# A change to a kernel

A Trainium2 kernel in Tile. Each change is traced through the code before it is run; then its result is given, and at the end why.

## The inputs

From the reference program:

~~~python
D_MODEL = 1024
BATCH = 1
SEQ = 512
DEPTH = 2
HEAD_DIM = 64
CHUNK = 64
FOX_HEADS = 4
FOX_BLOCK = 128
GLA_HEADS = 4
GLA_LOWRANK = 16
GLA_TAU = 16.0
RET_HEADS = 4
ROPE_THETA = 10000.0
SSD_HEADS = 8
SSD_GROUPS = 2
SSD_STATE = 64
SSD_CONV = 4
SSD_INNER = SSD_HEADS * HEAD_DIM
SSD_CONV_CH = SSD_INNER + 2 * SSD_GROUPS * SSD_STATE
FOX_W = FOX_HEADS * HEAD_DIM
GLA_W = GLA_HEADS * HEAD_DIM
RET_W = RET_HEADS * HEAD_DIM
N_BRANCH = 4
FFN_HIDDEN = ((8 * D_MODEL + 3 * 256 - 1) // (3 * 256)) * 256
NORM_EPS = 1e-6
IN_SPLITS = (FOX_W, FOX_W, FOX_W, FOX_HEADS,
             GLA_W, GLA_W, GLA_W, GLA_LOWRANK, GLA_W,
             RET_W, RET_W, RET_W, RET_W,
             SSD_INNER, SSD_CONV_CH, SSD_HEADS,
             N_BRANCH * D_MODEL)
N_IN = sum(IN_SPLITS)
kernel_name = 'hybrid_fox_gla_ret_ssd_trunk'
~~~

The reference program's inputs, by name, type and shape:

~~~text
x: float32 [1, 512, 1024]
positions: int32 [1, 512]
ln1: float32 [2, 1024]
ln2: float32 [2, 1024]
w_in: float32 [2, 1024, 8220]
fox_bf: float32 [2, 4]
fox_qn: float32 [2, 64]
fox_kn: float32 [2, 64]
gla_w2: float32 [2, 16, 256]
gla_b: float32 [2, 256]
gla_norm: float32 [2, 64]
ret_norm: float32 [2, 64]
ssd_conv_w: float32 [2, 4, 768]
ssd_conv_b: float32 [2, 768]
ssd_dt_bias: float32 [2, 8]
ssd_a_log: float32 [2, 8]
ssd_d: float32 [2, 8]
ssd_norm: float32 [2, 512]
w_up_a: float32 [2, 256, 1024]
w_up_b: float32 [2, 256, 1024]
w_up_c: float32 [2, 256, 1024]
w_up_d: float32 [2, 512, 1024]
w_out: float32 [2, 1024, 1024]
w_ffn_in: float32 [2, 1024, 5632]
w_ffn_out: float32 [2, 2816, 1024]
~~~

## The kernel

This version passes the check below. Parts that the changes do not touch are left out, as marked.

~~~python
import math
from contextlib import ExitStack
import numpy as np
import concourse.bass as bass
import concourse.tile as tile
from concourse import mybir
from concourse._compat import with_exitstack
F32 = mybir.dt.float32
F32R = mybir.dt.float32r
I32 = mybir.dt.int32
AF = mybir.ActivationFunctionType
ALU = mybir.AluOpType
AX = mybir.AxisListType
PSUM = bass.MemoryType.PSUM
P = 128
S = 512
D = 1024
KD = D // P
NB = S // P
FFN = 2816
NF = FFN // P
DEPTH = 2
NH = 4
EPS = 1e-6
BIG = -3.0e38
C_FQ, C_FK, C_FV, C_FF = 0, 256, 512, 768
C_GQ, C_GK, C_GV, C_GLR, C_GR = 772, 1028, 1284, 1540, 1556
C_RQ, C_RK, C_RV, C_RG = 1812, 2068, 2324, 2580
C_Z, C_X, C_DT, C_G = 2836, 3348, 4116, 4124
SLAB = 8
AHEAD = 2
WARM = 11
TILE = 5.2
LAG = 1
PACE = (4.5, 5.0, 5.0, 7.5)
WIDE = 256 + 28
PARTS = (6, 6, 6, 4)
PLAIN = 2
FRONT = 26 * 8 + 24 + 2 * 16 + 32 * 8 + 80 + 64 + 2 * PLAIN * KD
BLOCKS = FRONT + NF * KD
TOKEN = (10, 11, 12, 25, 26, 41, 42)
SLABS = DEPTH * BLOCKS // SLAB
HK = KD // 2
H = S // 2
QUADS = DEPTH * (NF - PLAIN) // 2 * 4
LOGG = np.log(1.0 - 2.0 ** (-5.0 - np.arange(NH, dtype=np.float64)))
def _const_parts():
    i = np.arange(P)
    same = (i[:, None] // 64) == (i[None, :] // 64)
    up = (i[:, None] <= i[None, :]).astype(np.float64)
    perm = np.zeros((P, P))
    for m in range(P):
        if m % 64 < 32:
            perm[m + 32, m] = -1.0
        else:
            perm[m - 32, m] = 1.0
    dret = np.zeros((P, NH, P))
    rel = i[None, :] - i[:, None]
    for h in range(NH):
        dret[:, h, :] = np.where(rel >= 0, np.exp(np.maximum(rel, 0) * LOGG[h]), 0.0) * 0.125
    qdec = np.zeros((P, 2, P))
    for j in range(2):
        for half in range(2):
            qdec[64 * half:64 * half + 64, j, :] = np.exp((i + 1.0) * LOGG[2 * j + half])[None, :]
    kdec = np.exp((P - 1.0 - i)[:, None] * LOGG[None, :]) * 0.125
    inv = (10000.0 ** (-np.arange(32) / 32.0))[i % 32][:, None]
    sgn = np.repeat(np.array([-1.0] * 4 + [1.0] * 8)[None, :], P, 0)
    one = np.ones((P, 1))
    exact = [
        ("uo", np.concatenate([up, np.ones((P, P))], 1)),
        ("lst", (i[:, None] > i[None, :]).astype(np.float64)),
        ("bones", same.astype(np.float64)),
        ("ubd", up * same),
        ("perm", perm),
        ("sel8", ((i[:, None] % 8 == np.arange(8)[None]) & (i[:, None] < 64)).astype(np.float64)),
        ("sel4", ((i[:, None] % 4 == np.arange(4)[None]) & (i[:, None] % 32 < 16) & (i[:, None] < 64)).astype(np.float64)),
    ]
    return exact, [
        ("ident", np.eye(P)),
        ("dret", dret.reshape(P, -1)),
        ("qdec", qdec.reshape(P, -1)),
        ("kdec", kdec),
        ("inv", inv),
        ("sgn", sgn),
        ("blk8", (i[:, None] // 8 == np.arange(4)[None]).astype(np.float64)),
        ("blk4", (i[:, None] // 4 == np.arange(4)[None]).astype(np.float64)),
        ("eps", one * EPS),
        ("one", one),
        ("hpi", one * (math.pi / 2)),
    ]
def _layout(parts):
    off, at = {}, 0
    for n, w in parts:
        off[n] = (at, w)
        at += w
    return off, at
EXACT_OFF, EXACT_N = _layout([(n, a.shape[1]) for n, a in _const_parts()[0]])
CONST_OFF, CONST_N = _layout([(n, a.shape[1]) for n, a in _const_parts()[1]])
PAR_OFF, PAR_N = _layout([
    ("ln1", 8), ("ln2", 8), ("fqn", 1), ("fkn", 1), ("gn", 1), ("rn", 1), ("sn", 4),
    ("cw", 24), ("cb", 6), ("dsk", 4), ("b12", 12), ("alog", 8), ("w2", 256),
])
def _bits8(v):
    m, e = math.frexp(v)
    return math.ldexp(math.floor(m * 256) / 256, e)
def _two_pi_parts():
    r, out = 2 * math.pi, []
    for _ in range(3):
        c = _bits8(r)
        out.append(c)
        r -= c
    return out + [float(np.float32(r))]
@with_exitstack
def trunk(ctx: ExitStack, tc: tile.TileContext, keys, qkeys, xin, pos, wst, wsq, par, ext, cst, out):
    nc = tc.nc
    V, A, G, T = nc.vector, nc.scalar, nc.gpsimd, nc.tensor
    cp = ctx.enter_context(tc.tile_pool(name="cp", bufs=1))
    gap = [ctx.enter_context(tc.tile_pool(name="gap0", bufs=1))]
    wp = ctx.enter_context(tc.tile_pool(name="wp", bufs=3))
    gap.append(ctx.enter_context(tc.tile_pool(name="gap1", bufs=1)))
    bp = ctx.enter_context(tc.tile_pool(name="bp", bufs=1))
    np_ = ctx.enter_context(tc.tile_pool(name="np", bufs=4))
    sp = ctx.enter_context(tc.tile_pool(name="sp", bufs=3))
    pm = ctx.enter_context(tc.tile_pool(name="pm", bufs=4, space=PSUM))
    px = ctx.enter_context(tc.tile_pool(name="px", bufs=4, space=PSUM))
    uid = [0]
    def nm(s):
        uid[0] += 1
        return f"{s}{uid[0]}"
    def pad(pool, n):
        pool.tile([P, n // 4], F32, tag=nm("pad"), name=nm("pad"))
    def piece(tag, shift=0):
        t = wp.tile([P, SLAB * P + 64], F32R, tag=tag, name=nm(tag))
        return t[:, shift:shift + SLAB * P]
    pools = {}
    def phase(**bufs):
        if not pools:
            for g, n in zip(gap, (64, 256)):
                if n:
                    pad(g, n)
        st = ExitStack()
        pad(st.enter_context(tc.tile_pool(name=nm("gap"), bufs=1)), 128 if "fp" in bufs else 64)
        for n, b in bufs.items():
            pools[n] = st.enter_context(tc.tile_pool(name=nm(n), bufs=b, reuse_waits="tile"))
        return st
    def mixers():
        return phase(gp=2, vp=2, bd=1, tp=33)
    def TT(dtype=F32):
        return pools["tp"].tile([P, S], dtype, tag="t", name=nm("t"))
    def NT(dtype=F32):
        return np_.tile([P, S], dtype, tag="n", name=nm("n"))
    def FT(shape, dtype=F32):
        return pools["fp"].tile(shape, dtype, tag="f", name=nm("f"))
    def MM():
        return pm.tile([P, S], F32, tag="mm", name=nm("mm"))
    def MX():
        return px.tile([P, S], F32, tag="mx", name=nm("mx"))
    def SM(shape, tag, bufs=None):
        return sp.tile(shape, F32, tag=tag, name=nm(tag), bufs=bufs)
    def chunked(ap, n=NB):
        return ap.rearrange("p (c t) -> p c t", c=n)
    def mm(o, l, r, start, stop):
        T.matmul(o, lhsT=l, rhs=r, start=start, stop=stop, skip_group_check=True)
    def mm3(o, l, r, start, stop):
        (lh, ll), (rh, rl) = l, r
        mm(o, lh, rh, start, False)
        mm(o, lh, rl, False, False)
        mm(o, ll, rh, False, stop)
    def mm2(o, l, r, start, stop):
        pairs = [(a, r) for a in l] if isinstance(l, tuple) else [(l, b) for b in r]
        for i, (a, b) in enumerate(pairs):
            mm(o, a, b, start and i == 0, stop and i == 1)
    def split(src, hi, lo):
        A.copy(out=hi, in_=src)
        V.tensor_tensor(out=lo, in0=src, in1=hi.bitcast(F32), op=ALU.subtract)
        return hi, lo
    def split_tile(t):
        return split(t, TT(F32R), TT(F32R))
    def split_small(t, shape, tag):
        return split(t, sp.tile(shape, F32R, tag=tag + "h", name=nm(tag), bufs=1), sp.tile(shape, F32R, tag=tag + "l", name=nm(tag), bufs=1))
    seen = {"set": None, "last": None}
    def order(a, b):
        tc.add_manual_dep(a.ins, b.ins.name, mybir.DependencyInfo(mybir.DependencyClass.NoSync, mybir.DependencyReason.DATA), reason="table")
    def act(out, in_, func, **kw):
        want = {AF.Ln: "natural_log_exp_and_others", AF.Exp: "natural_log_exp_and_others", AF.Silu: "silu_and_others", AF.Sin: "silu_and_others", AF.Sigmoid: "sigmoid_and_others"}.get(func)
        pre = None
        if want and want != seen["set"]:
            pre = A.preload_act_table_set(want)
            if seen["last"] is not None:
                order(pre, seen["last"])
            seen["set"] = want
            seen["pre"] = pre
        i = A.activation(out=out, in_=in_, func=func, **kw)
        if want:
            order(i, seen["pre"])
            seen["last"] = i
        return i
    raw, ready = [], []
    cap = [SLABS]
    def load():
        n = len(raw)
        if n < SLABS:
            t = wp.tile([P, SLAB * P], F32, tag="wr", name=nm("wr"), bufs=2)
            for h in halves(n):
                nc.sync.dma_start(out=t[:, h], in_=wst[n][:, h])
            raw.append(t)
    def halves(n):
        w = SLAB * P
        return [slice(0, w // 2), slice(w // 2, w)] if n < 2 else [slice(0, w)]
    def convert():
        n = len(ready)
        if n < SLABS:
            far = n % (BLOCKS // SLAB) in TOKEN
            hi, lo = (piece("wh", 16), piece("wl", 48)) if far else (piece("wh"), piece("wl"))
            for h in halves(n):
                split(raw[n][:, h], hi[:, h], lo[:, h])
            ready.append((hi, lo))
            raw[n] = None
    def ahead(n):
        while len(ready) < min(SLABS, cap[0], n):
            if len(raw) == len(ready):
                load()
            convert()
    def block(*key, width=1):
        n = len(keys)
        if n % SLAB == 0:
            ahead(n // SLAB + AHEAD)
            if n // SLAB:
                ready[n // SLAB - 1] = None
        for i in range(width):
            keys.append(key[:-1] + (key[-1] + i * P,))
        i = n % SLAB
        hi, lo = ready[n // SLAB]
        sl = slice(i * P, (i + width) * P)
        return hi[:, sl], lo[:, sl]
    def wide(l, k):
        if k % 3 == 0:
            n = len(keys)
            assert n % SLAB == 0
            ahead(n // SLAB + AHEAD)
            keys.extend([("wide", l, k, 0)] * SLAB)
        hi, lo = ready[len(keys) // SLAB - 1]
        assert (len(keys) // SLAB - 1) % (BLOCKS // SLAB) in TOKEN
        sl = slice((k % 3) * WIDE, (k % 3 + 1) * WIDE)
        return hi[:, sl], lo[:, sl]
    scope = mixers()
    x = cp.tile([P, KD, S], F32, name="x")
    pr = cp.tile([P, DEPTH, PAR_N], F32, name="pr")
# ... lines 249 to 257 left out
    cs = cp.tile([P, CONST_N], F32, name="cs")
    cr = cp.tile([P, EXACT_N], F32R, name="cr")
    posi = []
    def constants():
        for o in range(0, EXACT_N, S):
            w = min(S, EXACT_N - o)
            t = TT()
            nc.scalar.dma_start(out=t[:, :w], in_=ext[:, o:o + w])
            G.tensor_copy(out=cr[:, o:o + w], in_=t[:, :w])
        nc.scalar.dma_start(out=cs, in_=cst)
        posi.append(TT(I32))
        nc.scalar.dma_start(out=posi[0], in_=pos)
        nc.scalar.dma_start(out=pr[:, 1:], in_=par[:, 1:])
    warm = TT()
    G.memset(warm, 0.0)
    wps = MM()
    for _ in range(WARM):
        mm(wps[:, :P], warm[:, :P], warm[:, :P], True, True)
    def C(n):
        o, w = CONST_OFF[n]
        return cs[:, o:o + w]
    def R(n):
        o, w = EXACT_OFF[n]
        return cr[:, o:o + w]
    ident = C("ident")
    lst, bones, ubd, perm, uo = (R(n) for n in ("lst", "bones", "ubd", "perm", "uo"))
    sel8 = R("sel8").rearrange("p (g r) -> p r g", g=2)
    sel4 = R("sel4")
    U, ones = uo[:, :P], uo[:, P:2 * P]
    Uf = U.bitcast(F32)
    dret = C("dret").rearrange("p (h t) -> p h t", h=NH)
    qdec = C("qdec").rearrange("p (h t) -> p h t", h=2)
    kdec = C("kdec")
    eps, one, hpi = C("eps"), C("one"), C("hpi")
    cosT = cp.tile([P, S], F32, name="cosT")
    sinT = cp.tile([P, S], F32, name="sinT")
    def rotary():
        ang = TT()
        V.tensor_copy(out=ang, in_=posi.pop())
        V.tensor_scalar(out=ang, in0=ang, scalar1=C("inv"), scalar2=None, op0=ALU.mult)
        n = TT()
        V.tensor_scalar(out=n, in0=ang, scalar1=1.0 / (2 * math.pi), scalar2=12582912.0, op0=ALU.mult, op1=ALU.add)
        V.tensor_scalar(out=n, in0=n, scalar1=-12582912.0, scalar2=None, op0=ALU.add)
        for c in _two_pi_parts():
            V.scalar_tensor_tensor(out=ang, in0=n, scalar=-c, in1=ang, op0=ALU.mult, op1=ALU.add)
        V.tensor_scalar(out=ang, in0=ang, scalar1=3.1415925, scalar2=-3.1415925, op0=ALU.min, op1=ALU.max)
        act(out=sinT, in_=ang, func=AF.Sin)
        act(out=n, in_=ang, func=AF.Abs)
        act(out=cosT, in_=n, func=AF.Sin, scale=-1.0, bias=hpi)
    def newton(r, total, width, a=None):
        a = TT() if a is None else a
        V.scalar_tensor_tensor(out=a, in0=total, scalar=width * EPS, in1=r, op0=ALU.add, op1=ALU.mult)
        V.scalar_tensor_tensor(out=a, in0=a, scalar=-0.5 / width, in1=r, op0=ALU.mult, op1=ALU.mult)
        V.scalar_tensor_tensor(out=r, in0=a, scalar=1.5, in1=r, op0=ALU.add, op1=ALU.mult)
    def rstd_of(total, width):
        r = NT()
        act(out=r, in_=total, func=AF.Ln, scale=1.0 / width, bias=eps)
        act(out=r, in_=r, func=AF.Exp, scale=-0.5)
        newton(r, total, width, NT())
        return r
    class Norm:
        def __init__(self, gain, shift=0):
            self.gain = gain
            self.hi, self.lo = (self.room(t, shift) for t in ("xh", "xl"))
            self.part = []
        def room(self, tag, shift):
            t = bp.tile([P, KD * S + P // 2], F32R, tag=tag, name=nm(tag))
            return t[:, shift:shift + KD * S].rearrange("p (k s) -> p k s", k=KD)
        def __getitem__(self, k):
            return self.hi[:, k], self.lo[:, k]
        def feed(self, k, squares=True):
            g = self.gain[:, k:k + 1]
            act(out=self.hi[:, k], in_=x[:, k], func=AF.Copy, scale=g)
            V.scalar_tensor_tensor(out=self.lo[:, k], in0=x[:, k], scalar=g, in1=self.hi[:, k].bitcast(F32), op0=ALU.mult, op1=ALU.subtract)
            if squares:
                self.square(k)
        def square(self, k):
            last = k == KD - 1
            sq = NT()
            act(out=sq, in_=x[:, k], func=AF.Square)
            if k < 2:
                self.part.append(sq)
            else:
                e = G if k % 2 else V
                e.tensor_tensor(out=self.part[k % 2], in0=self.part[k % 2], in1=sq, op=ALU.add)
            if last:
                V.tensor_tensor(out=self.part[0], in0=self.part[0], in1=self.part[1], op=ALU.add)
                self.sum = self.part[0]
        def rstd(self, tokens=False):
            ps = MM()
            mm2(ps, ones, split(self.sum, NT(F32R), NT(F32R)), True, True)
            if tokens:
                pt = MM()
# ... lines 351 to 353 left out
            if tokens:
                self.rt = SM([P, NB], "rt", 1)
                act(out=self.rt, in_=pt[:, :NB], func=AF.Ln, scale=1.0 / D, bias=eps)
                act(out=self.rt, in_=self.rt, func=AF.Exp, scale=-0.5)
                newton(self.rt, pt[:, :NB], D, SM([P, NB], "rta", 1))
    def group(name, l, cols, src, nk, hook=None):
        ps = [MX() for _ in cols]
        for k in range(nk):
            if hook and k == 4:
                hook()
            for i, c in enumerate(cols):
                mm3(ps[i], block(name, l, k, c), src[k], k == 0, k == nk - 1)
        return ps
    def proj(name, l, c, src, nk):
        ps = MM()
        for k in range(nk):
            mm3(ps, block(name, l, k, c), src[k], k == 0, k == nk - 1)
        return ps
    def layer(l, n1, scope):
        sbd = pools["bd"].tile([P, 7, 2, P], F32, name=nm("sbd"))
# ... lines 374 to 376 left out
        def PR(n):
            o, w = PAR_OFF[n]
            return pr[:, l, o:o + w]
        fill = []
        owed = [0.0]
        def pull(us):
            owed[0] += us
            while owed[0] > 0 and fill:
                cost, f = fill.pop(0)
                f()
                owed[0] -= cost
        def drain(gen, us):
            for want in gen:
                pull(us * (1 if want is None else want))
        def mix(a, b):
            n = max(len(a), len(b))
            return [t for i in range(n) for l_ in (a, b) for t in l_[i:i + 1]]
        xs = [None] * 6
        sz = [None] * 4
        cw, cb = PR("cw"), PR("cb")
        def conv(i, src):
            c = TT()
            V.tensor_scalar(out=c, in0=src, scalar1=cw[:, 18 + i:19 + i], scalar2=cb[:, i:i + 1], op0=ALU.mult, op1=ALU.add)
            for d in (1, 2, 3):
                kk = 3 - d
                V.scalar_tensor_tensor(out=c[:, d:], in0=src[:, :S - d], scalar=cw[:, kk * 6 + i:kk * 6 + i + 1], in1=c[:, d:], op0=ALU.mult, op1=ALU.add)
            act(out=c, in_=c, func=AF.Silu)
            xs[i] = c
        def scaled(ps, scale=None):
            t = TT()
            if scale is None:
                V.tensor_tensor(out=t, in0=ps, in1=n1.r, op=ALU.mult)
            else:
                V.scalar_tensor_tensor(out=t, in0=ps, scalar=scale, in1=n1.r, op0=ALU.mult, op1=ALU.mult)
            return t
        def first():
            for k in range(KD):
                n1.square(k)
            constants()
# ... lines 416 to 426 left out
        def keep(dst, i, c, scale=None):
            def go():
                dst[i] = scaled(proj("w_in", l, c, n1, KD), scale)
            return TILE, go
        def tokmajor(dst, c, stacked=False):
            st = {}
            def go(half):
                def f():
                    if half == 0:
                        if not stacked:
                            dst.append(vp.tile([P, NB, 256], F32, tag="v", name=nm("v")))
# ... lines 438 to 460 left out
        gv = [vp.tile([P, NB, 256], F32, tag="v", name=nm("v"))]
# ... lines 462 to 469 left out
        for tb in range(NB):
# ... lines 471 to 473 left out
            act(out=gv[0][:, tb], in_=pw[tb][:, :256], func=AF.Copy, scale=rt)
        sg = C("sgn").unsqueeze(1).broadcast_to([P, NB, 12])
        V.tensor_tensor(out=v12, in0=v12, in1=sg, op=ALU.mult)
        e12 = SM([P, NB, 12], "e12", 1)
        act(out=e12, in_=v12, func=AF.Abs)
        act(out=e12, in_=e12, func=AF.Exp, scale=-1.0)
        z12 = SM([P, NB, 12], "z12", 1)
        V.tensor_scalar(out=z12, in0=e12, scalar1=2.0, scalar2=None, op0=ALU.add)
        V.reciprocal(out=z12, in_=z12)
        V.tensor_tensor(out=z12, in0=z12, in1=e12, op=ALU.mult)
        V.tensor_tensor(out=e12, in0=z12, in1=z12, op=ALU.mult)
        acc = SM([P, NB, 12], "acc12", 1)
        V.tensor_scalar(out=acc, in0=e12, scalar1=2.0 / 17, scalar2=None, op0=ALU.mult)
        for d in (15, 13, 11, 9, 7, 5, 3):
            V.scalar_tensor_tensor(out=acc, in0=acc, scalar=2.0 / d, in1=e12, op0=ALU.add, op1=ALU.mult)
        V.scalar_tensor_tensor(out=acc, in0=acc, scalar=2.0, in1=z12, op0=ALU.add, op1=ALU.mult)
        s12 = SM([P, NB, 12], "s12", 1)
        V.scalar_tensor_tensor(out=s12, in0=v12, scalar=0.0, in1=acc, op0=ALU.max, op1=ALU.add)
        lf = SM([P, NB, 4], "lf", 1)
        V.tensor_scalar(out=lf, in0=s12[:, :, :4], scalar1=-1.0, scalar2=None, op0=ALU.mult)
        dt = s12[:, :, 4:]
        ea = SM([P, 8], "ea", 1)
        act(out=ea, in_=PR("alog"), func=AF.Exp)
        dta = SM([P, NB, 8], "dta", 1)
        V.scalar_tensor_tensor(out=dta, in0=dt, scalar=-1.0, in1=ea.unsqueeze(1).broadcast_to([P, NB, 8]), op0=ALU.mult, op1=ALU.mult)
        glrT = sp.tile([96, S], F32R, tag="glrT", name=nm("glrT"), bufs=1)
        G.memset(glrT.bitcast(F32), 1.0)
        w2 = sp.tile([96, 256], F32R, tag="w2", name=nm("w2"), bufs=1)
        A.copy(out=w2, in_=PR("w2")[:96])
        V.tensor_tensor(out=w2[64:], in0=PR("w2")[64:96], in1=w2[64:].bitcast(F32), op=ALU.subtract)
        ps = MX()
        for tb in range(NB):
            T.transpose(ps[:16, tb * P:(tb + 1) * P], glr[:, tb], ident)
        A.copy(out=glrT[:16], in_=ps[:16])
        V.tensor_tensor(out=glrT[32:48], in0=ps[:16], in1=glrT[:16].bitcast(F32), op=ALU.subtract)
        A.copy(out=glrT[64:80], in_=ps[:16])
        lfp = SM([P, NB, 4], "lfp", 1)
        V.memset(lfp[:, 0], 0.0)
        for tb in range(1, NB):
            V.tensor_tensor(out=lfp[:, tb], in0=lfp[:, tb - 1], in1=lf[:, tb - 1], op=ALU.add)
        dts = split_small(dta, [P, NB, 8], "dts")
        def stacked_rows(ps, n, blocks):
            t, r = TT(), TT(F32R)
            if n < 32:
                V.memset(t[:32], 0.0)
            V.tensor_tensor(out=chunked(t[:n]), in0=ps[:n, :P].unsqueeze(1).broadcast_to([n, NB, P]), in1=C(blocks)[:n].unsqueeze(2).broadcast_to([n, NB, P]), op=ALU.mult)
            G.memset(r[64:].bitcast(F32), 0.0)
            A.copy(out=r[:32], in_=t[:32])
            V.tensor_tensor(out=r[32:64], in0=t[:32], in1=r[:32].bitcast(F32), op=ALU.subtract)
            return r
        def headnorm(pos_, gain, gates_, res):
            sq = []
            for po in pos_:
                t = TT()
                act(out=t, in_=po, func=AF.Square)
                sq.append(split_tile(t))
            yield
            pn, r = [], []
            for q in sq:
                ps = MX()
                mm2(ps, bones, q, True, True)
                pn.append(ps)
            yield
            for ps in pn:
                t = TT()
                act(out=t, in_=ps, func=AF.Ln, scale=1.0 / 64, bias=eps)
                r.append(t)
            for j, t in enumerate(r):
                act(out=t, in_=t, func=AF.Exp, scale=-0.5)
                newton(t, pn[j], 64)
                V.scalar_tensor_tensor(out=t, in0=pos_[j], scalar=gain, in1=t, op0=ALU.mult, op1=ALU.mult)
# ... lines 545 to 547 left out
        def ssd():
            Bt, Ct = xs[4], xs[5]
            pw = MX()
            dflat = tuple(t.rearrange("p c h -> p (c h)") for t in dts)
            mm2(pw[:, :32], lst, dflat, True, True)
            mm2(pw[:, 32:64], ones, dflat, True, True)
            wend = SM([P, NB, 8], "wend", 1)
            act(out=wend.rearrange("p c h -> p (c h)"), in_=pw[:, :32], func=AF.Exp)
            dec = SM([P, NB, 4], "dec", 1)
            ptot = pw[:, 32:64].rearrange("p (c g r) -> p c g r", c=NB, g=2)
            for g in range(2):
                act(out=dec[64 * g:64 * g + 64], in_=ptot[64 * g:64 * g + 64, :, g], func=AF.Exp)
            cbm = []
            pcb = [MX(), MX()]
            for c in range(NB):
                ts = slice(c * P, (c + 1) * P)
                for g in range(2):
                    gs = slice(64 * g, 64 * g + 64)
                    mm(pcb[g][:, ts], Bt[gs, ts], Ct[gs, ts], True, True)
            for ps in pcb:
                t = TT()
                V.tensor_tensor(out=chunked(t), in0=chunked(ps), in1=Uf.unsqueeze(1).broadcast_to([P, NB, P]), op=ALU.mult)
                cbm.append(t)
            yield
            ps = MX()
            for c in range(NB):
                T.transpose(ps[:, c * P:(c + 1) * P], Bt[:, c * P:(c + 1) * P], ident)
            btok = TT()
            A.copy(out=btok, in_=ps)
            ps = MX()
            mm(ps[:32, :P], dta.rearrange("p c h -> p (c h)"), Uf, True, True)
            rows = stacked_rows(ps, 32, "blk8")
            sel = TT(F32R)
            G.tensor_copy(out=sel.rearrange("p (r g n) -> p r g n", r=4, g=2), in_=sel8.unsqueeze(3).broadcast_to([P, 4, 2, 64]))
            xdt, xdw = [], []
            for c in range(NB):
                ps = MX()
                for i in range(4):
                    T.transpose(ps[:, i * P:(i + 1) * P], xs[i][:, c * P:(c + 1) * P], ident)
                t = TT()
                V.tensor_tensor(out=chunked(t, 8), in0=chunked(ps, 8), in1=dt[:, c].unsqueeze(2).broadcast_to([P, 8, 64]), op=ALU.mult)
                xdt.append(t)
                if c < NB - 1:
                    w = TT()
                    G.tensor_tensor(out=chunked(w, 8), in0=chunked(t, 8), in1=wend[:, c].unsqueeze(2).broadcast_to([P, 8, 64]), op=ALU.mult)
                    xdw.append(w)
                if c % 2:
                    yield
            hst = [None] * NB
            hp = [TT(), TT()]
            prev = None
            for c in range(NB - 1):
                ps = MX()
                for g in range(2):
                    gs = slice(64 * g, 64 * g + 64)
                    mm(ps[gs, :256], btok[:, c * P + 64 * g:c * P + 64 * g + 64], xdw[c][:, g * 256:(g + 1) * 256], True, True)
                t = hp[c // 2][:, (c % 2) * 256:(c % 2 + 1) * 256]
                if prev is None:
                    V.tensor_copy(out=t, in_=ps[:, :256])
                else:
                    V.tensor_tensor(out=chunked(t, 4), in0=chunked(prev, 4), in1=dec[:, c].unsqueeze(2).broadcast_to([P, 4, 64]), op=ALU.mult)
                    V.tensor_tensor(out=t, in0=t, in1=ps[:, :256], op=ALU.add)
                prev = t
                hst[c + 1] = t
            ce = []
            for r in range(4):
                ps = MX()
                mm(ps[:, P:], sel[:, r * P:(r + 1) * P], rows[:, P:], True, True)
                t = TT()
                act(out=t[:, P:], in_=ps[:, P:], func=AF.Exp)
                G.tensor_tensor(out=t[:, P:], in0=t[:, P:], in1=Ct[:, P:], op=ALU.mult)
                ce.append(t)
                if r % 2:
                    yield
            for i in range(4):
                yd[i] = TT()
            def spread(hf, g):
                us = []
                for cc in range(2):
                    c = 2 * hf + cc
                    u = []
                    for e, src in zip((V, G), dts):
                        t = TT(F32R)
                        e.tensor_tensor(out=chunked(t), in0=Uf.unsqueeze(1).broadcast_to([P, 4, P]), in1=src[:, c, 4 * g:4 * g + 4].bitcast(F32).unsqueeze(2).broadcast_to([P, 4, P]), op=ALU.mult)
                        u.append(t)
                    us.append(tuple(u))
                return us
            def decays(hf, g, us):
                ms = []
                for cc in range(2):
                    c = 2 * hf + cc
                    ps = MX()
                    mm2(ps, lst, us[cc], True, True)
                    t = TT()
                    act(out=t, in_=ps, func=AF.Exp)
                    V.tensor_tensor(out=chunked(t), in0=chunked(t), in1=cbm[g][:, c * P:(c + 1) * P].unsqueeze(1).broadcast_to([P, 4, P]), op=ALU.mult)
                    ms.append(t)
                return ms
            def output(hf, g, ms):
                gs = slice(64 * g, 64 * g + 64)
                po = MX()
                pv = po.rearrange("p (i c t) -> p i c t", i=2, c=2)
                cells = [(cc, ii, hh) for cc in range(2) for ii in range(2) for hh in range(2)]
                def out_of(cc, ii, hh):
                    return pv[64 * hh:64 * hh + 64, ii, cc]
                for cc, ii, hh in cells:
                    r = 2 * ii + hh
                    hd = 4 * g + r
                    mm(out_of(cc, ii, hh), xdt[2 * hf + cc][:, hd * 64:(hd + 1) * 64], ms[cc][:, r * P:(r + 1) * P], cc == 0 and ii == 0, False)
                cells = [x for x in cells if 2 * hf + x[0] > 0]
                for cc, ii, hh in cells:
                    r = 2 * ii + hh
                    c = 2 * hf + cc
                    mm(out_of(cc, ii, hh), hst[c][gs, r * 64:(r + 1) * 64], ce[r][gs, c * P:(c + 1) * P], False, (cc, ii) == cells[-1][:2])
                for ii in range(2):
                    i = 2 * g + ii
                    ts = slice(hf * 256, hf * 256 + 256)
                    V.scalar_tensor_tensor(out=yd[i][:, ts], in0=xs[i][:, ts], scalar=PR("dsk")[:, i:i + 1], in1=po[:, ii * 256:(ii + 1) * 256], op0=ALU.mult, op1=ALU.add)
            units = [(hf, g) for hf in range(2) for g in range(2)]
            us = spread(*units[0])
            ms = None
            for n in range(5):
                nxt = decays(*units[n], us) if n < 4 else None
                if n < 3:
                    us = spread(*units[n + 1])
                yield
                if n:
                    output(*units[n - 1], ms)
                ms = nxt
            for i in range(4):
                G.tensor_tensor(out=yd[i], in0=yd[i], in1=sz[i], op=ALU.mult)
            yield
            tot = []
            for g in range(2):
                sq = []
                for ii in range(2):
                    t = TT()
                    act(out=t, in_=yd[2 * g + ii], func=AF.Square)
                    sq.append(t)
                V.tensor_tensor(out=sq[0], in0=sq[0], in1=sq[1], op=ALU.add)
                tot.append(split_tile(sq[0]))
            yield
            pn = []
            for g in range(2):
                ps = MX()
                mm2(ps, ones, tot[g], True, True)
                pn.append(ps)
            yield
# ... lines 696 to 704 left out
        def gla():
# ... lines 706 to 716 left out
            for t in la:
                act(out=t, in_=t, func=AF.Exp, scale=-1.0)
            for h_, t in enumerate(la):
                act(out=t, in_=t, func=AF.Ln, bias=one)
                V.scalar_tensor_tensor(out=t, in0=pl[h_], scalar=0.0, in1=t, op0=ALU.min, op1=ALU.subtract)
                la[h_] = t
            yield 2
            qd, ki, ke, dcs = [], [], [], []
            for j in range(2):
# ... lines 726 to 729 left out
                e = TT()
                act(out=e, in_=ps, func=AF.Exp, scale=1.0 / 16)
                G.tensor_tensor(out=gq[j], in0=gq[j], in1=e, op=ALU.mult)
                en = TT()
                act(out=en, in_=ps, func=AF.Exp, scale=-1.0 / 16)
                V.tensor_tensor(out=en, in0=gk[j], in1=en, op=ALU.mult)
                bl = SM([P, 8], "bl", 2)
                p8 = ps.rearrange("p (n t) -> p n t", n=8)
                V.tensor_copy(out=bl, in_=p8[:, :, 63])
                dc = SM([P, 8], "dc", 2)
                act(out=dc, in_=bl, func=AF.Exp, scale=1.0 / 16)
                V.tensor_tensor(out=e.rearrange("p (n t) -> p n t", n=8), in0=bl.unsqueeze(2).broadcast_to([P, 8, 64]), in1=p8, op=ALU.subtract)
                act(out=e, in_=e, func=AF.Exp, scale=1.0 / 16)
                G.tensor_tensor(out=e, in0=gk[j], in1=e, op=ALU.mult)
                qd.append(gq[j])
# ... lines 745 to 749 left out
            for j in range(2):
                pa = [MX(), MX()]
                for tb in range(NB):
                    ts = slice(tb * P, (tb + 1) * P)
                    for half in range(2):
                        hs = slice(64 * half, 64 * half + 64)
                        mm(pa[half][:, ts], ki[j][hs, ts], qd[j][hs, ts], True, True)
                for half, ps in enumerate(pa):
                    t = TT()
                    tv, pv = chunked(t), chunked(ps)
                    G.memset(tv[:64, :, 64:], 0.0)
                    A.copy(out=tv[:64, :, :64], in_=pv[:64, :, :64])
# ... lines 762 to 795 left out
            pos_ = [MX(), MX()]
            for j, po in enumerate(pos_):
                for tb in range(NB):
                    ts = slice(tb * P, (tb + 1) * P)
                    for half in range(2):
                        hd = 2 * j + half
                        mm(po[64 * half:64 * half + 64, ts], gv[0][:, tb, hd * 64:(hd + 1) * 64], at[j, half][:, ts], tb == 0, False)
            for j, po in enumerate(pos_):
                for n in range(1, 8):
                    mm(po[:, n * 64:(n + 1) * 64], sbd[:, n - 1, j], qd[j][:, n * 64:(n + 1) * 64], False, n == 7)
# ... lines 806 to 809 left out
        def ret():
# ... lines 811 to 813 left out
            for t in sr:
                ps = MX()
                mm2(ps, perm, t, True, True)
                pp.append(ps)
            yield
            for ps, t in zip(pp, rq + rk):
                u = TT()
                V.tensor_tensor(out=u, in0=ps, in1=sinT, op=ALU.mult)
# ... lines 822 to 825 left out
            for j in range(2):
                t = TT()
                G.tensor_tensor(out=chunked(t), in0=chunked(rq[j]), in1=qdec[:, j].unsqueeze(1).broadcast_to([P, NB, P]), op=ALU.mult)
                qd.append(t)
            ms = {}
            for j in range(2):
                pa = [MX(), MX()]
                for tb in range(NB):
                    ts = slice(tb * P, (tb + 1) * P)
                    for half in range(2):
                        hs = slice(64 * half, 64 * half + 64)
                        mm(pa[half][:, ts], rk[j][hs, ts], rq[j][hs, ts], True, True)
                for half, ps in enumerate(pa):
                    t = TT()
                    V.tensor_tensor(out=chunked(t), in0=chunked(ps), in1=dret[:, 2 * j + half].unsqueeze(1).broadcast_to([P, NB, P]), op=ALU.mult)
                    ms[j, half] = t
                yield
            kt = []
            for j in range(2):
# ... lines 845 to 847 left out
                t = TT()
                V.tensor_tensor(out=t.rearrange("p (c h n) -> p c h n", c=NB, h=2), in0=ps.rearrange("p (c h n) -> p c h n", c=NB, h=2), in1=kdec[:, 2 * j:2 * j + 2].unsqueeze(1).unsqueeze(3).broadcast_to([P, NB, 2, 64]), op=ALU.mult)
                kt.append(t)
            yield
# ... lines 852 to 867 left out
            pos_ = [MX(), MX()]
            for j, po in enumerate(pos_):
                for c in range(NB):
                    ts = slice(c * P, (c + 1) * P)
                    for half in range(2):
                        hd = 2 * j + half
                        mm(po[64 * half:64 * half + 64, ts], rv[0][:, c, hd * 64:(hd + 1) * 64], ms[j, half][:, ts], c == 0, False)
            for j, po in enumerate(pos_):
                for c in range(1, NB):
                    ts = slice(c * P, (c + 1) * P)
# ... lines 878 to 883 left out
        def fox_squares():
            for t in fq + fk:
                u = TT()
                act(out=u, in_=t, func=AF.Square)
                fsq.append(split_tile(u))
        cq = SM([P, 16], "cq", 1)
        frows = []
        def fox_sums():
            ps = MX()
            mm(ps[:, :16], Uf, lf.rearrange("p c h -> p (c h)"), True, False)
            mm(ps[:, :16], ones.bitcast(F32), lfp.rearrange("p c h -> p (c h)"), False, True)
            V.tensor_copy(out=cq, in_=ps[:, :16])
        def fox_rows():
            ps = MX()
            T.transpose(ps[:16, :P], cq, ident)
            frows.append(stacked_rows(ps, 16, "blk4"))
        def fox():
            rows = frows.pop()
# ... lines 902 to 908 left out
            for q in fsq:
                ps = MX()
                mm2(ps, bones, q, True, True)
                pn.append(ps)
            rs_ = []
            for ps in pn:
                u = TT()
                act(out=u, in_=ps, func=AF.Ln, scale=1.0 / 64, bias=eps)
                rs_.append(u)
            for i, u in enumerate(rs_):
                act(out=u, in_=u, func=AF.Exp, scale=-0.5)
                newton(u, pn[i], 64)
                V.scalar_tensor_tensor(out=qk[i], in0=qk[i], scalar=g8 if i < 2 else PR("fkn"), in1=u, op0=ALU.mult, op1=ALU.mult)
            yield 2
            stk = {}
            def stack(j, half):
# ... lines 925 to 933 left out
                ps = MX()
                mm(ps, sel4[:, hd:hd + 1].broadcast_to([P, P]), rows, True, True)
                ck = TT()
                A.copy(out=ck, in_=ps)
                stk[hd] = (q2, kh, kl, ck)
            def score(j, half, qb):
                hd = 2 * j + half
                hs = slice(64 * half, 64 * half + 64)
                W = (qb + 1) * P
# ... lines 943 to 951 left out
                rs = SM([P, 1], "frs", 4)
                act(out=z[:, :W], in_=z[:, :W], func=AF.Exp, bias=mx, accum_out=rs)
                V.reciprocal(out=rs, in_=rs)
                V.tensor_scalar(out=z[:, :W], in0=z[:, :W], scalar1=rs, scalar2=None, op0=ALU.mult)
                return z
            def value(hd, runs, zs, po):
# ... lines 958 to 964 left out
                hi, lo = TT(F32R), TT(F32R)
                split(ps[:, :W], hi[:, :W], lo[:, :W])
                for (kb, q0), o in zip(runs, at):
                    q1 = 2 * (q0 // 2) + 2
                    n = (q1 - q0) * P
# ... lines 970 to 973 left out
            def finish(hd, po, t):
                hs = slice(64 * (hd % 2), 64 * (hd % 2) + 64)
                u = TT()
                A.copy(out=u[:64], in_=po[64:])
                V.tensor_tensor(out=t[hs], in0=po[:64], in1=u[:64], op=ALU.add)
                if hd % 2:
                    ya[hd // 2] = split_tile(t)
# ... lines 981 to 1010 left out
        def silus(cols):
            tiles = []
            gates["r"] = tiles
            def go(i, c):
                def f():
                    tiles.append(scaled(proj("w_in", l, c, n1, KD)))
                    if i == len(cols) - 1:
                        for t in tiles:
                            act(out=t, in_=t, func=AF.Silu)
                return f
            return [(TILE, go(i, c)) for i, c in enumerate(cols)]
        def gate_quad(b, q):
            st = {}
            def go(i):
                def f():
                    if i == 0:
                        st["t"] = gp.tile([P, 4, S], F32, tag="g", name=nm("g"))
                        gates.setdefault(b, []).append(st["t"])
                    ps = proj("w_in", l, C_G + b * D + (4 * q + i) * P, n1, KD)
                    V.tensor_tensor(out=st["t"][:, i], in0=ps, in1=n1.r, op=ALU.mult)
                    if i == 3:
                        act(out=st["t"], in_=st["t"], func=AF.Sigmoid)
                return f
            return [(TILE, go(i)) for i in range(4)]
        def ups(b, ys_, name, quad, first, last):
            def go(d):
                def f():
                    ps = MM()
                    for k, y in enumerate(ys_):
                        mm3(ps, block(name, l, k, d * P), y, k == 0, k == len(ys_) - 1)
                    sgm = gates[b][quad][:, d % 4]
# ... lines 1042 to 1051 left out
        def up_of(b, q):
            ys_, name = {0: (ya, "w_up_a"), 1: (yb, "w_up_b"), 2: (yc, "w_up_c"), 3: (yd, "w_up_d")}[b]
            return ups(b, ys_, name, q, b == 3, b == 0)
# ... lines 1055 to 1070 left out
        def resid(ps, d, norm):
            V.tensor_tensor(out=x[:, d], in0=ps, in1=x[:, d], op=ALU.add)
            if norm is not None:
                norm.feed(d)
        m = merged
        for i, ps in enumerate(group("w_out", l, [P * d for d in range(4)], m, KD)):
            resid(ps, i, n2)
        for d in range(4, KD):
# ... lines 1079 to 1086 left out
        tb_ = {n: tuple(pools["tq"].tile([P, HK, H], F32R, tag=n + h, name=nm(n + h)) for h in "hl") for n in ("t1", "t2", "t3")}
# ... lines 1088 to 1091 left out
        def sums():
# ... lines 1093 to 1100 left out
            def make(n, f):
                t = FT([P, HK, H])
                for i in range(2):
                    a, b = f(i)
                    V.tensor_tensor(out=t[:, 2 * i:2 * i + 2], in0=a, in1=b, op=ALU.subtract)
                split(t, *tb_[n])
                return t
            t1 = make("t1", lambda i: (xg[i][:, :, two], xg[i][:, :, one_]))
# ... lines 1109 to 1111 left out
        RIGHT = {1: "b11", 2: "b21", 3: "b22", 4: "t4", 5: "t1", 6: "t2", 7: "t3"}
        LATE = (1, 2, 4)
        OF = {1: "11", 2: "12", 4: "22"}
        def strassen(units):
            n = len(units)
            st = [{} for _ in units]
            stream = [(0, 1), (0, 2)]
            for u in range(n):
# ... lines 1120 to 1125 left out
            def load(u):
                for q, (dk, dm) in (("11", (0, 0)), ("12", (HK, 0)), ("21", (0, 1)), ("22", (HK, 1))):
                    if q == "22":
                        t = wp.tile([P, SLAB * P], F32, tag="wr", name=nm("wr"), bufs=2)
                    else:
                        t = pools["rp"].tile([P, SLAB * P], F32, tag="rq", name=nm("rq"))
                    j = len(qkeys) // SLAB
                    for base in (0, FFN):
                        qkeys.extend([("w_ffn_in", l, k + dk, base + (units[u] + dm) * P) for k in range(HK)])
                    nc.sync.dma_start(out=t, in_=wsq[j])
                    st[u][q] = t, j
            def sub(o, a, b, op=ALU.subtract):
                V.tensor_tensor(out=o, in0=a, in1=b, op=op)
                return o
            def LT():
                return pools["lp"].tile([P, SLAB * P], F32R, tag="l", name=nm("l"))
            def early(u, p):
                t, j = st[u][OF[p]]
                lo = piece("wl", 32)
                A.activation(out=lo, in_=t, func=AF.Copy, scale=-1.0)
                G.dma_start(out=lo, in_=wsq[j], accum_op=ALU.add)
                st[u]["lo", p] = lo
            def prep(u, p):
# ... lines 1149 to 1155 left out
                if p == 6:
                    s1 = wp.tile([P, SLAB * P], F32, tag="wr", name=nm("wr"), bufs=2)
                    s["s1"] = sub(s1, a21, a22, ALU.add)
                    sub(a21, a11, a21)
                    sub(a11, s1, a11)
                    s[p] = split(a11, hi, LT())
                    if u + 1 < len(units):
                        load(u + 1)
                    return
                if p == 3:
                    sub(a12, a12, a11)
                t = {5: s["s1"], 7: a21, 3: a12}[p]
                s[p] = split(t, hi, LT())
            done_ = {"early": 0, "prep": 0}
            def upto(what, n, f, want):
                while done_[what] < min(n, len(stream)):
                    u, p = stream[done_[what]]
                    done_[what] += 1
                    if want(p):
                        f(u, p)
            def begin(i):
                if i < 0:
                    if not done_["early"]:
                        load(0)
                    upto("early", -i, early, lambda p: p in LATE)
                    return
                upto("prep", i + 3, prep, lambda p: True)
                upto("early", i + 6, early, lambda p: p in LATE)
            def product(u, p):
                s = st[u]
                hi, lo = s.pop(p)
                if p in (1, 2, 5):
                    s["abc"[(1, 2, 5).index(p)]] = [MM(), MM()] if p == 1 else [MX(), MX()]
                bank = s["b" if p == 2 else "c" if p in (3, 5) else "a"]
                rh, rl = tb_[RIGHT[p]]
                for g in range(2):
                    for k in range(HK):
                        sl = slice((HK * g + k) * P, (HK * g + k + 1) * P)
                        mm3(bank[g][:, :H], (hi[:, sl], lo[:, sl]), (rh[:, k], rl[:, k]), p in (1, 2, 5) and k == 0, k == HK - 1)
            def collect(u, p, have):
                s = st[u]
                left, right = slice(0, H), slice(H, S)
                def copy(n):
                    for g in range(2):
                        s[n, g] = pools["ep"].tile([P, H], F32, tag="e", name=nm("e"))
                        A.copy(out=s[n, g], in_=s["a"][g][:, :H])
                def plus(n, bank, i, cols):
                    for g in range(2):
                        V.tensor_tensor(out=s["t"][g][:, i, cols], in0=s[bank][g][:, :H], in1=s.pop((n, g)), op=ALU.add)
# ... lines 1205 to 1218 left out
            def run():
                for i, (u, p) in enumerate(stream):
                    begin(i)
                    if i >= len(stream) - 2:
                        ahead(len(keys) // SLAB + AHEAD - len(stream) + 1 + i)
                    product(u, p)
                    collect(u, p, None)
                assert done_["prep"] == len(stream)
            return begin, run
        acts = []
        def swiglu(a, u):
            V.tensor_tensor(out=a, in0=a, in1=n2.r.unsqueeze(1).broadcast_to([P, 2, S]), op=ALU.mult)
            act(out=a, in_=a, func=AF.Silu)
            V.tensor_tensor(out=a, in0=a, in1=u, op=ALU.mult)
            hi, lo = split(a, FT([P, 2, S], F32R), FT([P, 2, S], F32R))
            acts.extend((hi[:, i], lo[:, i]) for i in range(2))
        def ready_for(n):
            m = PLAIN if n == 0 else sum(PARTS[:n])
            return strassen(list(range(m, sum(PARTS[:n + 1]), 2)))
        nn = None
        begin, run = ready_for(0)
        def hook():
            sums()
            begin(-2)
# ... lines 1243 to 1249 left out
        V.tensor_tensor(out=a, in0=a, in1=u, op=ALU.mult)
        hi, lo = split(a, FT([P, 2, S], F32R), FT([P, 2, S], F32R))
        acts.extend((hi[:, i], lo[:, i]) for i in range(2))
        for part, n in enumerate(PARTS):
# ... lines 1254 to 1260 left out
            def done(ps, d):
                t = FT([P, 2, S])[:, 0]
                V.tensor_tensor(out=t, in0=ps, in1=n2.r, op=ALU.mult)
                V.tensor_tensor(out=x[:, d], in0=x[:, d], in1=t, op=ALU.add)
                if end and not last:
                    nn.feed(d)
                elif end:
                    nc.sync.dma_start(out=out[:, d], in_=x[:, d])
# ... lines 1269 to 1296 left out
def _params(inp):
    f = np.float32
    par = np.zeros((P, DEPTH, PAR_N), f)
    def put(l, n, a):
        o, w = PAR_OFF[n]
        par[:a.shape[0], l, o:o + w] = a
    def col(v):
        return v.reshape(-1, P).T
    for l in range(DEPTH):
        put(l, "ln1", col(inp["ln1"][l]))
        put(l, "ln2", col(inp["ln2"][l]))
        for n, s in (("fqn", "fox_qn"), ("fkn", "fox_kn"), ("gn", "gla_norm"), ("rn", "ret_norm")):
            put(l, n, np.tile(inp[s][l], 2)[:, None])
# ... lines 1310 to 1320 left out
def kernel(**inputs):
# ... lines 1322 to 1329 left out
    aps = {n: nc.dram_tensor(f"in_{n}_dram", list(s), t, kind="ExternalInput").ap() for n, (s, t) in shapes.items()}
    out = nc.dram_tensor("out_0_dram", [P, KD, S], F32, kind="ExternalOutput").ap()
# ... lines 1332 to 1358 left out
~~~

## The check

Each version is built for the chip and then run in the instruction-level simulator with its race detector on. The run must end, and the outputs must be finite and agree with the reference within bounds. A version can fail by a data race, a semaphore race, a deadlock, NaN or inf, wrong values, a read of memory that it has not written, or a refusal by the build. The simulator fills memory that was never written with NaN and refuses most reads of bytes that still belong to an earlier tile. Tile gives a tile its slot at its first write; tiles of one tag take their slots in the order in which the code first writes them, while other ready work may be reordered; a deadlock over slots is found when the kernel is built. The race detector takes semaphore waits and drains, with what follows from them, as order. Queue order serves between TensorE's matmuls and transposes, except in the row-tile case below; on another engine it does not order a compute instruction's write after an earlier compute instruction's read, whatever the distance. It also counts as data races, when nothing orders them, two engines on one PSUM bank and 32-partition quadrant, reads included; two matmuls from different row tiles of one tiling mode into one bank and quadrant; and two Pool instructions in which different Q7 cores both read or both write the same 16 partitions, the cores being counted from each operand's start partition. A wait on an engine's compute instruction covers its earlier compute instructions. Most reads of SBUF or PSUM bytes last written under another tensor's name are refused, padding included.

## Change 1, to the kernel above

~~~diff
--- before.py
+++ after.py
@@ -73,6 +73,7 @@
         ("ubd", up * same),
         ("perm", perm),
         ("sel8", ((i[:, None] % 8 == np.arange(8)[None]) & (i[:, None] < 64)).astype(np.float64)),
+        ("selc", ((i[:, None] % 32 // 4 == np.arange(8)[None]) & (i[:, None] < 64)).astype(np.float64)),
         ("sel4", ((i[:, None] % 4 == np.arange(4)[None]) & (i[:, None] % 32 < 16) & (i[:, None] < 64)).astype(np.float64)),
     ]
     return exact, [
@@ -83,6 +84,7 @@
         ("inv", inv),
         ("sgn", sgn),
         ("blk8", (i[:, None] // 8 == np.arange(4)[None]).astype(np.float64)),
+        ("blkc", np.where(i < 64, 1.0, -1.0)[:, None] * (i[:, None] % 4 == np.arange(4)[None])),
         ("blk4", (i[:, None] // 4 == np.arange(4)[None]).astype(np.float64)),
         ("eps", one * EPS),
         ("one", one),
@@ -135,7 +137,7 @@
     pools = {}
     def phase(**bufs):
         if not pools:
-            for g, n in zip(gap, (64, 256)):
+            for g, n in zip(gap, (32, 256)):
                 if n:
                     pad(g, n)
         st = ExitStack()
@@ -282,7 +284,7 @@
     ident = C("ident")
     lst, bones, ubd, perm, uo = (R(n) for n in ("lst", "bones", "ubd", "perm", "uo"))
     sel8 = R("sel8").rearrange("p (g r) -> p r g", g=2)
-    sel4 = R("sel4")
+    sel4, selc = R("sel4"), R("selc")
     U, ones = uo[:, :P], uo[:, P:2 * P]
     Uf = U.bitcast(F32)
     dret = C("dret").rearrange("p (h t) -> p h t", h=NH)
@@ -512,12 +514,15 @@
         for tb in range(1, NB):
             V.tensor_tensor(out=lfp[:, tb], in0=lfp[:, tb - 1], in1=lf[:, tb - 1], op=ALU.add)
         dts = split_small(dta, [P, NB, 8], "dts")
-        def stacked_rows(ps, n, blocks):
+        def stacked_rows(ps, n, blocks, low=None):
             t, r = TT(), TT(F32R)
             if n < 32:
                 V.memset(t[:32], 0.0)
             V.tensor_tensor(out=chunked(t[:n]), in0=ps[:n, :P].unsqueeze(1).broadcast_to([n, NB, P]), in1=C(blocks)[:n].unsqueeze(2).broadcast_to([n, NB, P]), op=ALU.mult)
-            G.memset(r[64:].bitcast(F32), 0.0)
+            if low is None:
+                G.memset(r[64:].bitcast(F32), 0.0)
+            else:
+                G.tensor_copy(out=chunked(r[64:]), in_=C(low)[64:].unsqueeze(2).broadcast_to([64, NB, P]))
             A.copy(out=r[:32], in_=t[:32])
             V.tensor_tensor(out=r[32:64], in0=t[:32], in1=r[:32].bitcast(F32), op=ALU.subtract)
             return r
@@ -577,6 +582,15 @@
             ps = MX()
             mm(ps[:32, :P], dta.rearrange("p c h -> p (c h)"), Uf, True, True)
             rows = stacked_rows(ps, 32, "blk8")
+            heads = stacked_rows(ps, 32, "blkc", "blkc")
+            ch, cl = (sp.tile([32, P], F32R, tag=n, name=nm(n), bufs=1) for n in ("csh", "csl"))
+            split(ps[:32, :P], ch, cl)
+            pick = [TT(F32R), TT(F32R)]
+            for n, t in enumerate(pick):
+                part = selc[:, 4 * n:4 * n + 4]
+                G.tensor_copy(out=chunked(t[:64]), in_=part[:64].bitcast(F32).unsqueeze(2).broadcast_to([64, NB, P]))
+                for e, a, b in ((V, 64, ch), (G, 96, cl)):
+                    e.tensor_tensor(out=chunked(t[a:a + 32]), in0=part[:32].bitcast(F32).unsqueeze(2).broadcast_to([32, NB, P]), in1=b.bitcast(F32).unsqueeze(1).broadcast_to([32, NB, P]), op=ALU.mult)
             sel = TT(F32R)
             G.tensor_copy(out=sel.rearrange("p (r g n) -> p r g n", r=4, g=2), in_=sel8.unsqueeze(3).broadcast_to([P, 4, 2, 64]))
             xdt, xdw = [], []
@@ -621,25 +635,16 @@
                     yield
             for i in range(4):
                 yd[i] = TT()
-            def spread(hf, g):
-                us = []
-                for cc in range(2):
-                    c = 2 * hf + cc
-                    u = []
-                    for e, src in zip((V, G), dts):
-                        t = TT(F32R)
-                        e.tensor_tensor(out=chunked(t), in0=Uf.unsqueeze(1).broadcast_to([P, 4, P]), in1=src[:, c, 4 * g:4 * g + 4].bitcast(F32).unsqueeze(2).broadcast_to([P, 4, P]), op=ALU.mult)
-                        u.append(t)
-                    us.append(tuple(u))
-                return us
-            def decays(hf, g, us):
+            def decays(hf, g):
                 ms = []
                 for cc in range(2):
                     c = 2 * hf + cc
                     ps = MX()
-                    mm2(ps, lst, us[cc], True, True)
+                    n = 2 * c + g
+                    mm(ps, pick[n // 4][:, n % 4 * P:n % 4 * P + P], heads, True, True)
                     t = TT()
-                    act(out=t, in_=ps, func=AF.Exp)
+                    V.tensor_scalar(out=t, in0=ps, scalar1=0.0, scalar2=None, op0=ALU.min)
+                    act(out=t, in_=t, func=AF.Exp)
                     V.tensor_tensor(out=chunked(t), in0=chunked(t), in1=cbm[g][:, c * P:(c + 1) * P].unsqueeze(1).broadcast_to([P, 4, P]), op=ALU.mult)
                     ms.append(t)
                 return ms
@@ -664,12 +669,9 @@
                     ts = slice(hf * 256, hf * 256 + 256)
                     V.scalar_tensor_tensor(out=yd[i][:, ts], in0=xs[i][:, ts], scalar=PR("dsk")[:, i:i + 1], in1=po[:, ii * 256:(ii + 1) * 256], op0=ALU.mult, op1=ALU.add)
             units = [(hf, g) for hf in range(2) for g in range(2)]
-            us = spread(*units[0])
             ms = None
             for n in range(5):
-                nxt = decays(*units[n], us) if n < 4 else None
-                if n < 3:
-                    us = spread(*units[n + 1])
+                nxt = decays(*units[n]) if n < 4 else None
                 yield
                 if n:
                     output(*units[n - 1], ms)
~~~

### Trace

1. Hunks in order.
- `selc` joins `exact`: 8 more columns in `cr` (F32R); `EXACT_N` goes from 780 to 788.
- `blkc` joins the plain constants: 4 more columns in `cs`, +1 on rows 0 to 63 and -1 on rows 64 to 127 where `i % 4` equals the column.
- The first pad in `gap` goes from 64 to 32 bytes.
- `selc = R("selc")` is a new name.
- `stacked_rows` takes `low`; with it, GpSimd copies `C(low)[64:]` into `r[64:]` in place of the memset.
- `ssd` adds `heads` (two tiles of tag "t"), `ch` and `cl` (tags "csh", "csl", [32, 128]), and `pick` (two tiles of tag "t"), written by VectorE and GpSimd.
- `spread` is removed. `decays` uses one `mm` of a `pick` slice against `heads` into an "mx" bank, then a `min` with 0 and an Exp.
- The unit loop drops `us`.

2. Constants. Is `selc` written before it is read? `constants()` loops `range(0, EXACT_N, S)`: o = 0 with w = 512, and o = 512 with w = 276, which covers all 788 columns of `cr`. `cs` is loaded whole. The lines of `kernel` that fill `ext` and `cst` are left out.

3. Space. `cr` grows by 32 bytes, `cs` by 16, the pad shrinks by 32, and `ch`, `cl` add 512 bytes each per partition. The growth is about 1 KiB; the total cannot be formed, since the pool sizes of the second phase are left out.

4. Values, old form. `mm2(ps, lst, us[cc])` gave ps[s, r, t] = sum over k of lst[k, s]·U[k, t]·dta[k, c, 4g+r], that is the sum over s < k <= t, which is cum[t] - cum[s] for s <= t and 0 otherwise.

5. Values, new form. `ps[:32, :P]` holds cum[m, t] with m = 8c + h.
- `heads` row m, block r, is hi(cum[m, t]·(m % 4 == r)); rows 32 to 63 hold the lo part; rows 64 to 127 hold -(i % 4 == r).
- `pick` block n: rows 0 to 63 hold (i % 32 // 4 == n); rows 64 to 95 hold that mask times ch[m, s]; rows 96 to 127 the mask times cl[m, s].
- With n = 2c + g, m // 4 == n gives m = 8c + 4g + r, the wanted head. Rows 64 + m and 96 + m keep m % 4.
- First unit: c = 0, g = 0, n = 0, `pick[0][:, 0:128]`, rows m = 0 to 3. Middle: c = 1, g = 1, n = 3, `pick[0][:, 384:512]`, m = 12 to 15. Last: c = 3, g = 1, n = 7, `pick[1][:, 384:512]`, m = 28 to 31.
- The product is cum[t] - cum[s]. For s > t it is positive, since `dta` is negative; `min` clamps it to 0 and Exp gives 1, which `cbm` (masked by `Uf`) zeroes. The formula agrees, with no overflow. The difference of two fp32 cumulative sums adds rounding of order 1e-7 times |cum|.

6. Coverage of writes. `heads`: `r[:32]`, `r[32:64]` and `r[64:]` are all written over 512 columns. `pick`: `t[:64]`, `t[64:96]` and `t[96:128]` are all written. `split(ps[:32, :P], ch, cl)` writes both tiles fully before `pick` reads them. No unwritten byte is read.

7. Operand legality. The VectorE `tensor_tensor` takes `part[:32]` and `ch`, both starting at partition 0, so its two SBUF inputs share a quadrant; the output starts at 64. No GpSimd operand is in PSUM: `part`, `cl`, `C(low)` are SBUF. `V.tensor_scalar(out=t, in0=ps, ...)` has one PSUM input. The `mm` writes 512 fp32 columns, one bank, with start and stop set, and both operands are F32R over 128 partitions.

8. PSUM readers. `ps[:32]` is now read by VectorE twice in `stacked_rows`, by ScalarE in `split`, then by VectorE. Tile serializes two engines on one bank within a tensor. The tile lives a little longer, but its readers need only "t" and `sp` slots, not "mx" slots. In `decays` the only reader of the bank is now VectorE.

9. Slots of tag "t" (33). Removed: up to 4 `spread` tiles per unit, live across a yield. Added: `heads` r and two `pick` tiles, live from the second stage into the `decays` stage (`pick[0]` to its second call, `heads` r and `pick[1]` to the last), plus one short-lived `t`. At the `decays` stage the count falls by at least one. In the `xdt`, `ce` stages it rises by three, where `xdw` and `btok` are live for part of the time. The tiles held by `fill` work are left out, so a slot deadlock cannot be counted and stays open as a lesser possibility.

10. GpSimd neighbours. The check counts two Pool instructions in which different Q7 cores both read or both write the same 16 partitions, cores counted from each operand's start partition. The new Pool sequence for n = 0:
- P1: `G.tensor_copy(out=chunked(t[:64]), in_=part[:64]...)`: cores 0 to 3 write partitions 0 to 63 of `pick[0]` and read `cr` rows 0 to 63 by the same cores.
- P2: `e.tensor_tensor(out=chunked(t[96:128]), in0=part[:32], in1=cl)`: counted from each start, cores 0 and 1 read `cr` rows 0 to 31 and `cl`, and write partitions 96 to 127.
- For n = 1, P3 and P4 repeat on `pick[1]`.
- P5: `G.tensor_copy(out=sel..., in_=sel8...)`: 128 partitions, so cores 6 and 7 write partitions 96 to 127 of `sel`.
- Before them, P0: `G.tensor_copy(out=chunked(r[64:]), in_=C(low)[64:]...)`: cores 0 to 3 read `cs` rows 64 to 127 and write `heads` rows 64 to 127.

11. Do these pairs count? If the rule is on partitions alone, P0 (cores 2, 3 on 96 to 127), P2 (cores 0, 1) and P5 (cores 6, 7) conflict. The passing code already has `G.memset(r[64:]...)` beside P5, on different tiles, and passes. On shared bytes: P1 and P2 both read `part` rows 0 to 31 with cores 0 and 1, the same cores. P2 and P4 both read `cl` with cores 0 and 1. P1 and P2 write disjoint partitions of `pick[0]`. P0 reads the `blkc` columns, which no other Pool instruction reads in this layer; in the next layer the same cores read them.

12. Pool writer of `cr`. `G.tensor_copy(out=cr[:, o:o + w], ...)` wrote rows 0 to 63 with cores 0 to 3, and P1, P2 read those rows with the same cores. The Trainium skill, GPSIMD Engine Reference, warns that a read of partitions another core wrote needs a wait; here the cores match, and Tile tracks the read after write.

13. Slot reuse. A "t" slot taken by `pick` or `heads` may have had a Pool accessor under other cores; the pool is opened with `reuse_waits="tile"`, and Tile releases a tile after all its accessors. The removed `spread` carried only waits on `dts`, `Uf` and its own tiles; `dts` is still read by `mm2(pw...)`.

14. Weighing. The arithmetic matches, all bytes are written, and no printed pair shares bytes under different cores. Open risks, by order met: a build refusal (space, or the GpSimd write shifted from partition 0 to 96), a slot deadlock, then a Pool race at P2. P2 is the riskiest access; its reads `part[:32]` and `cl` use cores 0 and 1 throughout, and `t[a:a + 32]` with a = 96 has no other writer. The forecast is a pass.

Verdict before the run: it passes the check (chance of passing: 62 in 100).

### Result

The version passed the check. It also gave the right result on a Trainium2 chip.

## Why change 1 passed

A near version produced NaN or inf:

~~~text
NonfiniteError: dt.float32@mx208_1128_set:[[512, 128], [1, 512]]_acted has 3670 nonfinite elements, 5.5999755859375%
~~~

From that version to this one:

~~~diff
--- before.py
+++ after.py
@@ -138,5 +138,5 @@
     def phase(**bufs):
         if not pools:
-            for g, n in zip(gap, (64, 256)):
+            for g, n in zip(gap, (32, 256)):
                 if n:
                     pad(g, n)
@@ -644,6 +644,7 @@
                     mm(ps, pick[n // 4][:, n % 4 * P:n % 4 * P + P], heads, True, True)
                     t = TT()
-                    act(out=t, in_=ps, func=AF.Exp)
-                    V.scalar_tensor_tensor(out=chunked(t), in0=chunked(t), scalar=1.0, in1=cbm[g][:, c * P:(c + 1) * P].unsqueeze(1).broadcast_to([P, 4, P]), op0=ALU.min, op1=ALU.mult)
+                    V.tensor_scalar(out=t, in0=ps, scalar1=0.0, scalar2=None, op0=ALU.min)
+                    act(out=t, in_=t, func=AF.Exp)
+                    V.tensor_tensor(out=chunked(t), in0=chunked(t), in1=cbm[g][:, c * P:(c + 1) * P].unsqueeze(1).broadcast_to([P, 4, P]), op=ALU.mult)
                     ms.append(t)
                 return ms
~~~

The new `decays` forms cum[t] - cum[s] with one `mm` of a `pick` slice against `heads`, with no mask on it. The old `mm2(ps, lst, us[cc], ...)` gave 0 for s >= t. The new product is positive for s > t, because `dta` is -dt·ea and so not positive. Exp of a large positive value overflows fp32.

The line that keeps it right is `V.tensor_scalar(out=t, in0=ps, scalar1=0.0, scalar2=None, op0=ALU.min)`, placed before `act(out=t, in_=t, func=AF.Exp)`. Exp then yields at most 1, and `cbm`, masked by `Uf`, zeroes those entries. For s <= t the exact value is not positive, so the clamp removes only rounding.

The near version ran `act(out=t, in_=ps, func=AF.Exp)` on the raw bank and applied `min` with 1.0 afterwards. Its message names an "mx" tile of 128 by 512, suffixed `_acted`, with 3670 nonfinite elements, 5.6% of 65536: likely that Exp's result. The rule comes from the message: a nonfinite value on the way fails the run, even where a later `min` would bring inf down to 1. The near version on a chip: not run. The passing version gave the right result on a chip.

The trace in hindsight. Step 5 decided it: the product is positive for s > t, `min` clamps it before Exp, and `cbm` zeroes those entries. Steps 2, 3 and 9 rested on left-out lines (`kernel`, the second phase's pools, the `fill` tiles), and step 11 weighed the Pool pairs on shared bytes, which the check's rule does not ask for. The pass settles the open doubts for the check: space, the slots of tag "t", the GpSimd write to `t[a:a + 32]` at a = 96, and the Pool pairs. Step 14 ranked that GpSimd write as the riskiest access, while the near run shows the fragile place was the clamp of step 5.

To carry over. Where a masked sum feeding Exp is replaced by an unmasked difference of cumulative sums, check the sign of the entries that a later mask discards, and that the clamp stands before the Exp and not after it.
